# A change to a kernel

A Trainium2 kernel in raw Bass. Each change is traced through the code before it is run; then its result is given, and at the end why.

## The inputs

From the reference program:

~~~python
D_MODEL = 1024
BATCH = 1
SEQ = 256
DEPTH = 1
POOL_WINDOWS = (2, 4, 8, 16)
N_POOL_GROUPS = len(POOL_WINDOWS)
POOL_WIDTH = D_MODEL // 2
POOL_GROUP = POOL_WIDTH // N_POOL_GROUPS
N_HEADS = 4
HEAD_DIM = D_MODEL // 16
V_HEAD_DIM = 2 * HEAD_DIM
QK_WIDTH = N_HEADS * 2 * HEAD_DIM
ATTN_WIDTH = N_HEADS * V_HEAD_DIM
Q_BLOCK = 128
OFF_POOL = 0
OFF_Q = OFF_POOL + POOL_WIDTH
OFF_K = OFF_Q + QK_WIDTH
OFF_V = OFF_K + QK_WIDTH
OFF_GP = OFF_V + ATTN_WIDTH
OFF_GA = OFF_GP + D_MODEL
IN_WIDTH = OFF_GA + D_MODEL
N_GROUPS = 4
EXPERTS_PER_GROUP = 8
N_EXPERTS = N_GROUPS * EXPERTS_PER_GROUP
TOP_K = 2
D_EXPERT = D_MODEL // 2
ROW_BLOCK = 512
EPS = 1e-6
DEPTH_2 = 2
NUM_MIXERS = 4
RMS_EPS = 1e-6
ROPE_THETA = 500000.0
ATTN_BLOCK = 128
SSM_D_INNER = 2 * D_MODEL
SSM_HEAD_DIM = 64
SSM_N_HEADS = SSM_D_INNER // SSM_HEAD_DIM
SSM_D_STATE = 128
SSM_N_GROUPS = 8
SSM_CONV = 4
SSM_CHUNK = 128
SSM_BC_DIM = SSM_N_GROUPS * SSM_D_STATE
SSM_DT_MIN = 0.001
SSM_DT_MAX = 0.1
def setup_inputs(seed=0):
    out = dict(first_inputs(seed))
    for name, value in second_inputs(seed + 1).items():
        if name != "x":
            out[name + "_2"] = value
    return out
def setup_inputs(seed=0):
    import zlib
    import numpy as np
    out = dict(_drawn_inputs(seed))
    spreads = {}
    factors = {'q_norm_g': 3.627,
     'k_norm_g': 5.664,
     'lambda_k1': 8.0,
     'lambda_q2': 8.0,
     'subln_g': 6.114,
     'b_router_group': 5.578,
     'b_router_expert': 3.218,
     'norm_w_2': 2.897,
     'final_norm_w_2': 2.869,
     'ssm_conv_b_2': 3.236,
     'ssm_D_2': 7.093,
     'ssm_norm_w_2': 4.241,
     'mla_q_norm_w_2': 8.0,
     'mla_kv_norm_w_2': 8.0}
    for name, (base, spread) in spreads.items():
        noise = np.random.default_rng([zlib.crc32(name.encode()), seed]).standard_normal(out[name].shape)
        drawn = base * np.exp(spread * noise) if base else spread * noise
        out[name] = __import__('jax').numpy.asarray(drawn.astype(out[name].dtype))
    for name, factor in factors.items():
        out[name] = (out[name] * factor).astype(out[name].dtype)
    return out
~~~

## The kernel

This version passes the check below. Parts that the changes do not touch are left out, as marked.

~~~python
import math
from contextlib import ExitStack
import numpy as np
import concourse.bass as bass
from concourse import mybir
F32 = mybir.dt.float32
F32R = mybir.dt.float32r
BF16 = mybir.dt.bfloat16
I32 = mybir.dt.int32
ALU = mybir.AluOpType
ACT = mybir.ActivationFunctionType
AX_X = mybir.AxisListType.X
P = 128
T = 256
NB = T // P
# ... lines 16 to 29 left out
SG, SR, SP_, SN = 8, 4, 64, 128
SH = SG * SR
CONV = 4
# ... lines 33 to 79 left out
PARAM_WIDTHS = dict(
    g1=KT, g2=KT, gs=KT, gm=KT, pool_scale=4, qg=1, kg=1, subln=1, lam=4 * HD1, router_b=NG + NE,
    conv_w=32 * CONV, conv_b=32, dt_b=SH, a_log=SH, d_skip=SH, ssm_g=16, cq_g=3, ckv_g=2,
# ... lines 83 to 88 left out
def program(nc, weights, params, consts, x, final_g, out, cmap, stages="1ESM"):
    NCONST = sum(w for _, w in cmap.values())
    ctx = ExitStack()
    with ctx:
        def sbuf(name, shape, dt=F32):
            return ctx.enter_context(nc.sbuf_tensor(name, shape, dt))
        ring = sbuf("ring", [P, RING, UNIT])
        w_hi, w_lo = sbuf("w_hi", [P, WBUFS, PIECE], F32R), sbuf("w_lo", [P, WBUFS, PIECE], F32R)
        x_hi, x_lo = sbuf("x_hi", [P, 16, T], F32R), sbuf("x_lo", [P, 16, T], F32R)
        a_hi, a_lo = sbuf("a_hi", [P, 2 * SH], F32R), sbuf("a_lo", [P, 2 * SH], F32R)
        neg_hi, neg_lo = sbuf("neg_hi", [P, 2 * SH], F32R), sbuf("neg_lo", [P, 2 * SH], F32R)
        upto, ones = sbuf("upto_r", [P, P], F32R), sbuf("ones_r", [P, P], F32R)
        con = sbuf("con", [P, NCONST])
# ... lines 102 to 108 stand in the diff
            o, w = cmap[name]
            return con[:, o:o + w]
        def C16(name):
            return C(name).bitcast(BF16)
        def PR(name):
            o, w = PARAMS[name]
            return par[:, o:o + w]
# ... lines 116 to 123 left out
        def buf(at, *shape):
            return view(work, at, *shape)
        def three(ap, b):
            return ap.rearrange("p (a b) -> p a b", b=b)
# ... lines 128 to 130 left out
        def S(name):
            if name not in sems:
                sems[name] = ctx.enter_context(nc.semaphore(name))
            return sems[name]
# ... lines 135 to 147 left out
        def is_filled(ins, name):
            ins.then_inc(filled[where[name][0]], 1)
            piece_at[name] = len(last_use)
        def wait_filled(e, name):
            e.wait_ge(filled[where[name][0]], where[name][1])
        def is_drained(ins, name):
            ins.then_inc(drained[where[name][0]], 1)
        def wait_drained(e, name):
            e.wait_ge(drained[where[name][0]], where[name][1])
        def tile(name):
            return bank[where[name][0]]
        def chain(e, name):
            n = [0]
            def link(ins):
                n[0] += 1
                ins.then_inc(S(name), 1)
                e.wait_ge(S(name), n[0])
# ... lines 165 to 169 left out
        piece_at, hi_at = {}, {}
# ... lines 171 to 176 left out
        first_b = PIECES_A if "1" in stages else 0
        first_m = first_b + (PIECES_S if "S" in stages else 0)
        pairs_known = S("pairs_known")
# ... lines 180 to 185 stand in the diff
        A_v, A_sig = buf(5184, NB, 512), buf(6208, KT, 2, T)
        A_sq, A_o, A_gt = buf(10304, 8, T), buf(10304, NB, 512), buf(11328, 2, 512)
        A_pl, A_dT = buf(12352, 2, 4 * (UPAD + T)), buf(14528, 4, T)
# ... lines 189 to 194 left out
        E_y = buf(7424, 2, 512)
        XW = PASSES * NE + 2
        E_rank, E_w = buf(8448, NB, XW), buf(8448 + 2 * XW, NB, XW)
# ... lines 198 to 204 stand in the diff
        S_dt, S_dtT = buf(14604, 12, 64), buf(15372, T)[0:SH, :]
        S_tri = [x_[:, 0:4, :].rearrange("p (a b) t -> p a (b t)", a=2) for x_ in (x_hi, x_lo)]
        S_xdt, S_xde = buf(15372, 2, 256), buf(15884, 256)
        S_Bt, S_st, S_yo, S_xd = buf(16140, SG, P), buf(17164, 2, 256), buf(17676, 256), buf(17932, 256)
# ... lines 209 to 216 left out
        def splitter(e, limit, split):
            done = [0]
            def until(n):
                while done[0] <= min(n, limit[0] - 1):
                    split(done[0])
                    done[0] += 1
            return until
        def conv_silu(j, act):
            act.wait_ge(S("conv_sum"), j + 1)
# ... lines 226 to 232 left out
                dst = S_xsT[:, (j - 16) % 3, :]
            nc.scalar.activation(dst, S_cv[:, j % 3, :], ACT.Silu).then_inc(S("conv_out"), 1)
        def xs_out(j, await_tile):
# ... lines 236 to 241 stand in the diff
            def next_piece():
                n = len(last_use)
                pe.wait_ge(split_lo, n + 1)
# ... lines 245 to 255 left out
            def xpart(k, lo=0, hi=T):
                return [x_[:, k, lo:hi] for x_ in (x_hi, x_lo)]
# ... lines 258 to 479 left out
            if "S" in stages:
                norm_T("n3", S_xn)
                norm_T_wait("n3")
                nm, n = "dtT", next_piece()
                t = new_tile(pe, nm)
                for k in range(KT):
                    m = products(t[0:SH, 0:T], wpart(n, k * SH, SH), xpart(k), k == 0, k == KT - 1)
                is_filled(m, nm)
                piece_used(nm)
                def turn_xs(j):
                    n = f"xsT{j}"
                    t = new_tile(pe, n)
                    pe.wait_ge(S("conv_out"), 16 + j + 1)
                    for b in range(NB):
                        m = pe.transpose(t[:, b * P:b * P + P], S_xsT[:, j % 3, b * P:b * P + P], ident)
                    is_filled(m, n)
                for j in range(32):
                    channel_tile(f"xbc{j}")
                    if j == 0:
                        n = "dt"
                        t = new_tile(pe, n)
                        wait_drained(pe, "dtT")
                        for b in range(NB):
                            m = pe.transpose(t[:, b * SH:(b + 1) * SH], S_dtT[:, b * P:b * P + P],
                                             ident[0:SH, 0:SH])
# ... lines 505 to 517 left out
                is_filled(pe.matmul(t[:, 64:96], C("ones"), av[:, 0:SH], start=True, stop=True), n)
# ... lines 519 to 528 left out
                def decays(i):
                    g, c = divmod(i, 2)
                    n = f"seg{i}"
                    t = new_tile(pe, n)
                    pe.matmul(t[:, :], C16("ident16"), C16("future").unsqueeze(1).to_broadcast([P, SR, P]), start=True,
                              stop=False, skip_group_check=True)
                    hs = slice(c * SH + g * SR, c * SH + (g + 1) * SR)
                    for a in (neg_hi, neg_lo):
                        pe.matmul(t[:, :], upto[:, :], a[:, hs].unsqueeze(2).to_broadcast([P, SR, P]),
# ... lines 538 to 547 left out
                def mixes(i):
                    g, c = divmod(i, 2)
                    n = f"yd{i}"
# ... lines 551 to 564 left out
                        m = pe.matmul(t[:, 256:512], S_CT[:, g, P:T], S_st[:, g % 2, :], start=True, stop=True)
                    is_filled(m, n)
                for i in range(2 * SG + 1):
                    if i < 2 * SG:
# ... lines 569 to 578 stand in the diff
                                             S_xs[:, b, (2 * i + k) * P:(2 * i + k + 1) * P], ident)
                    is_filled(m, n)
                for i in range(8):
                    wait_drained(pe, f"yT{i}")
# ... lines 583 to 675 left out
        def _(act):
# ... lines 677 to 685 left out
            until = splitter(act, limit, split_high)
            def await_tile(name):
                until(piece_at[name] + 2)
                wait_filled(act, name)
# ... lines 690 to 694 left out
            def high_tiles(tag, gain, tiles, n_per, k0):
                for i in range(tiles):
                    n = f"{tag}{i}"
                    await_tile(n)
# ... lines 699 to 707 left out
            def take(name, dst, src, func=ACT.Copy, **kw):
                await_tile(name)
                is_drained(nc.scalar.activation(dst, src, func, **kw), name)
# ... lines 711 to 713 left out
            if "1" in stages:
                norm_stats("n1", A_xn)
                act.wait_ge(S("lam_dot"), 1)
                nc.scalar.activation(lamv[:, 2:4], lamv[:, 0:2], ACT.Exp).then_inc(S("lam_exp"), 1)
# ... lines 718 to 730 left out
                for i in range(4):
                    n = f"sq{i}"
                    await_tile(n)
                    is_drained(nc.scalar.activation(A_sq[:, 2 * i:2 * i + 2, :], three(tile(n)[:, :], T), ACT.Sqrt,
                                                    bias=eps, scale=1.0 / HD1), n)
                def exps(h):
                    for m_ in range(2):
                        n = f"s{h}_{m_}"
                        await_tile(n)
# ... lines 740 to 743 left out
                        nc.scalar.activation(A_p[:, 2 * (h % 2) + m_, 0:P], tile(n)[:, 0:P], ACT.Exp,
                                             bias=mx[:, q:q + 1], accum_out=sm[:, q:q + 1])
                        is_drained(nc.scalar.activation(A_p[:, 2 * (h % 2) + m_, P:384], tile(n)[:, P:384], ACT.Exp,
                                                        bias=mx[:, q + 1:q + 2], accum_out=sm[:, q + 1:q + 2]), n)
# ... lines 748 to 751 left out
                for g in range(4):
                    n = f"pw{g}"
                    await_tile(n)
                    hi_at[n] = high(x_hi[:, 8 + g, :], tile(n)[:, 0:T], scale=PR("pool_scale")[:, g:g + 1])
                for h in range(H1):
                    for b in range(NB):
                        act.wait_ge(drained[where[f"o{h}"][0]], where[f"o{h}"][1])
                        m = nc.scalar.activation(A_junk[:, 4 * b + h, :], A_o[:, b, h * P:h * P + P], ACT.Square,
                                                 accum_out=ss[:, b * 4 + h:b * 4 + h + 1])
                link(m)
                nc.scalar.activation(rt[:, 0:8], ss[:, 0:8], ACT.Sqrt, bias=eps, scale=1.0 / P)\
                    .then_inc(S("o_rt"), 1)
                for i in range(2):
                    n = f"oT{i}"
                    await_tile(n)
                    hi_at[n] = high(x_hi[:, 12 + 2 * i:14 + 2 * i, :], three(tile(n)[:, :], T), scale=sg08)
                for j in range(KT):
                    until(piece_at[f"up{j}"] + 2)
                    act.wait_ge(S("mix_sum"), j + 1)
                    hi_at["mix", j] = high(x_hi[:, j, :], A_m32[:, j % 4, :])
                until(PIECES_A)
            if "E" in stages:
# ... lines 774 to 780 left out
                nc.scalar.activation(gap, gap, ACT.Exp).then_inc(S("route_exp"), 1)
# ... lines 782 to 784 left out
                with act.Fori(0, rounds) as it:
                    for two in range(2):
# ... lines 787 to 790 left out
                        nc.scalar.activation(E_hdT, three(Dk[:, :], P), ACT.Copy).then_inc(S("hdt_out"), 1)
# ... lines 792 to 796 left out
            if "S" in stages:
                if "E" in stages:
                    act.wait_ge(S("moe_taken"), 4)
                limit[0] = first_b + PIECES_S
                norm_stats("n3", S_xn)
                V = lambda k: S_dt[:, k, :]
                until(first_b + 1)
                high_tiles("n3_T", PR("gs"), 4, 2, 0)
                until(piece_at["dt"] + 2)
                act.wait_ge(S("dt_abs"), 1)
                link(nc.scalar.activation(V(3), V(2), ACT.Exp, scale=-1.0))
                link(nc.scalar.activation(V(11)[:, 0:SH], PR("a_log"), ACT.Exp))
                nc.scalar.activation(V(4), V(3), ACT.Ln, bias=1.0).then_inc(S("dt_ln"), 1)
                act.wait_ge(S("pad_zero"), 1)
                for j in range(32):
                    n = f"xbc{j}"
                    src = tile(n)[:, 0:T]
                    await_tile(n)
                    if j >= 3:
                        act.wait_ge(S("conv_out"), j - 2)
                    ch = (j + 16) % 32
                    nc.scalar.activation(S_raw[:, j % 3, 3:3 + T], src, ACT.Copy)
                    is_drained(nc.scalar.activation(S_cv[:, j % 3, :], src, ACT.Identity,
                                                    scale=PR("conv_w")[:, ch * CONV + 3:ch * CONV + 4],
                                                    bias=PR("conv_b")[:, ch:ch + 1]), n)
                    if j >= 1:
                        conv_silu(j - 1, act)
                conv_silu(31, act)
                for c in range(4):
                    for b in range(NB):
                        n = f"z{c}_{b}"
                        take(n, S_z[:, b, c * 512:(c + 1) * 512], tile(n)[:, :], ACT.Silu)
                until(piece_at["acum"] + 2)
                def tri_low(i):
                    g, c = divmod(i, 2)
                    if i >= 2:
                        wait_filled(act, f"seg{i - 2}")
                    for r in range(SR):
                        h = c * SH + g * SR + r
# ... lines 836 to 841 stand in the diff
                tri_low(1)
                act.wait_ge(S("acum_out"), 1)
                nc.scalar.activation(V(8), V(5), ACT.Exp).then_inc(S("decay_exp"), 1)
                for i in range(2 * SG):
                    g, c = divmod(i, 2)
                    n = f"seg{i}"
                    await_tile(n)
                    if i >= 2:
                        wait_drained(act, f"cb{i - 2}")
                    is_drained(nc.scalar.activation(S_E[:, i % 2, :], tile(n)[:, :], ACT.Exp), n)
                    if i + 2 < 2 * SG:
                        tri_low(i + 2)
# ... lines 854 to 866 stand in the diff
                for c in range(2):
                    for b in range(NB):
                        wait_drained(act, f"so{c}_{b}")
            if "M" in stages:
                limit[0] = first_m + PIECES_M
                norm_stats("n4", M_xn)
                until(first_m + 1)
                high_tiles("n4_T", PR("gm"), 4, 2, 0)
                for b in range(NB):
                    n = f"cq{b}"
                    await_tile(n)
                    nc.scalar.activation(M_cq[:, b, :], tile(n)[:, 0:MQL], ACT.Copy)
                    is_drained(nc.scalar.activation(M_junk[:, b, 0:MQL], tile(n)[:, 0:MQL], ACT.Square,
                                                    accum_out=ss[:, b:b + 1]), n)
                for b in range(NB):
                    n = f"ckv{b}"
                    await_tile(n)
                    nc.scalar.activation(M_ckv[:, b, :], tile(n)[:, 0:MKVL], ACT.Copy)
                    is_drained(nc.scalar.activation(M_junk[:, 2 + b, 0:MKVL], tile(n)[:, 0:MKVL], ACT.Square,
                                                    accum_out=ss[:, 2 + b:3 + b]), n)
                wait_drained(act, "ckv1")
                wait_drained(act, "cq1")
                nc.scalar.activation(rt[:, 0:2], ss[:, 0:2], ACT.Sqrt, bias=eps, scale=1.0 / MQL)
                nc.scalar.activation(rt[:, 2:4], ss[:, 2:4], ACT.Sqrt, bias=eps, scale=1.0 / MKVL)\
                    .then_inc(S("lat_rt"), 1)
                for i in range(MH // 2):
                    take(f"mz{i}", M_z[:, 2 * i:2 * i + 2, :], three(tile(f"mz{i}")[:, :], T), ACT.Silu)
                high_tiles("ckvT", PR("ckv_g"), 1, 2, ckv0)
                high_tiles("cqT", PR("cq_g"), 2, 2, cq0)
                for i in range(MH // 2):
                    take(f"kn{i}", M_kn[:, 2 * i:2 * i + 2, :], three(tile(f"kn{i}")[:, :], T))
                def q_copy(i):
                    take(f"qn{i}", M_qn[:, 2 * (i % 2):2 * (i % 2) + 2, :], three(tile(f"qn{i}")[:, :], T))
                def o_high(h):
                    until(piece_at[f"mo{h}"] + 2)
                    wait_drained(act, f"mo{h}")
                    hi_at["g", h] = high(x_hi[:, h, :], M_z[:, h, :])
                q_copy(0)
                for h in range(MH):
                    n = f"ms{h}"
                    await_tile(n)
# ... lines 908 to 911 left out
                    nc.scalar.activation(M_p[:, h % 3, 0:P], tile(n)[:, 0:P], ACT.Exp, scale=MSCALE,
                                         bias=mx[:, q:q + 1], accum_out=sm[:, q:q + 1])
                    is_drained(nc.scalar.activation(M_p[:, h % 3, P:384], tile(n)[:, P:384], ACT.Exp, scale=MSCALE,
                                                    bias=mx[:, q + 1:q + 2], accum_out=sm[:, q + 1:q + 2]), n)
# ... lines 916 to 923 left out
                until(first_m + PIECES_M)
# ... lines 925 to 935 left out
        def _(dve):
# ... lines 937 to 944 left out
            until = splitter(dve, limit, split_low)
            def await_tile(name):
                until(piece_at[name] + 2)
                wait_filled(dve, name)
# ... lines 949 to 952 left out
            def low_tiles(tag, gain, tiles, n_per, k0):
                for i in range(tiles):
                    n = f"{tag}{i}"
                    await_tile(n)
# ... lines 957 to 962 left out
                    is_drained(m, n)
# ... lines 964 to 969 left out
            def norm_out(tag, dst, gain):
                for i in range(KT // 2):
                    n = f"{tag}_T{i}"
                    wait_filled(dve, n)
                    is_drained(v.tensor_tensor(dst[:, 2 * i:2 * i + 2, :], three(tile(n)[:, :], T),
                                               PR(gain)[:, 2 * i:2 * i + 2].unsqueeze(2).to_broadcast([P, 2, T]),
                                               ALU.mult), n)
            def residual(tag):
                for c in range(2):
                    for b in range(NB):
                        n = f"{tag}{c}_{b}"
                        await_tile(n)
                        dst = res[:, b, c * 512:(c + 1) * 512]
                        is_drained(v.tensor_tensor(dst, tile(n)[:, :], dst, ALU.add), n)
# ... lines 984 to 989 left out
            if "1" in stages:
# ... lines 991 to 1005 left out
                for j in range(8):
                    n = f"qk{j}"
                    await_tile(n)
                    is_drained(v.tensor_copy(A_qk[:, j, :], tile(n)[:, 0:T]), n)
# ... lines 1010 to 1027 left out
                def maxima(h):
                    for m_ in range(2):
                        n = f"s{h}_{m_}"
                        await_tile(n)
# ... lines 1032 to 1036 left out
                def combine(h):
# ... lines 1038 to 1049 left out
                    v.scalar_tensor_tensor(out=A_a[:, h % 2, P:384], in0=p1[:, P:384], scalar=sm[:, q + 3:q + 4],
                                           in1=p0[:, P:384], op0=ALU.mult, op1=ALU.add).then_inc(S("a_ready"), 1)
                def probs_out(h):
                    n = f"at{h}"
                    await_tile(n)
                    if h >= 2:
                        wait_filled(dve, f"o{h - 2}")
                    is_drained(v.tensor_copy(A_aT[:, h % 2, :], tile(n)[:, 0:384]), n)
                def o_out(h):
                    n = f"o{h}"
                    await_tile(n)
                    is_drained(v.tensor_copy(A_o[:, :, h * P:h * P + P], three(tile(n)[:, 0:T], P)), n)
# ... lines 1062 to 1069 left out
                for g in range(4):
                    n = f"pw{g}"
                    await_tile(n)
                    is_drained(low(n, x_lo[:, 8 + g, :], tile(n)[:, 0:T], PR("pool_scale")[:, g:g + 1],
# ... lines 1074 to 1080 left out
                for i in range(2):
                    n = f"oT{i}"
                    await_tile(n)
                    sl = slice(12 + 2 * i, 14 + 2 * i)
                    is_drained(low(n, x_lo[:, sl, :], three(tile(n)[:, :], T), sg08, x_hi[:, sl, :], hi_at[n]), n)
# ... lines 1086 to 1089 left out
                for j in range(KT):
                    n = f"up{j}"
                    await_tile(n)
                    if j >= 2:
                        dve.wait_ge(S("mix_sum"), j - 1)
                    is_drained(v.tensor_tensor(three(A_gt[:, j % 2, :], T), three(tile(n)[:, :], T), A_sig[:, j, :, :],
# ... lines 1096 to 1100 left out
            if "E" in stages:
# ... lines 1102 to 1114 left out
                is_drained(v.tensor_tensor(lg, three(tile(n)[:, 0:NB * NL], NL),
# ... lines 1116 to 1134 left out
                v.tensor_tensor(mem, e1, e2, ALU.add).then_inc(S("member_ready"), 1)
# ... lines 1136 to 1154 left out
                is_drained(v.tensor_reduce(cm, cnt, AX_X, ALU.max), n)
# ... lines 1156 to 1163 left out
                link(v.tensor_reduce(cf[:, 3:4], cf[:, 0:3], AX_X, ALU.add))
# ... lines 1165 to 1167 left out
                g2 = PR("g2")
                def picks(e):
                    bc = [P, NB, 2, SLOTS]
                    v.tensor_tensor(E_S.rearrange("p b (j s) -> p b j s", s=SLOTS),
                                    C("slot").unsqueeze(1).unsqueeze(1).to_broadcast(bc),
                                    E_rank[:, :, e].unsqueeze(3).to_broadcast(bc), ALU.is_equal)\
                        .then_inc(S("pick_ready"), 1)
                def weighted(e):
                    bc = [P, NB, 2, SLOTS]
                    v.tensor_tensor(E_SW.rearrange("p b (j s) -> p b j s", s=SLOTS),
                                    E_S.rearrange("p b (j s) -> p b j s", s=SLOTS),
                                    E_w[:, :, e].unsqueeze(3).to_broadcast(bc), ALU.mult)\
                        .then_inc(S("weight_ready"), 1)
                def tokens_out(half, sem):
                    v.tensor_tensor(E_xe[:, 4 * half:4 * half + 4, :], three(A[:, :], P),
                                    g2[:, 4 * half:4 * half + 4].unsqueeze(2).to_broadcast([P, 4, P]), ALU.mult)\
# ... lines 1184 to 1213 left out
            if "S" in stages:
# ... lines 1215 to 1217 left out
                norm_apply("n3", S_xn)
                v.tensor_copy(upto[:, :], C("upto"))
                v.tensor_copy(ones[:, :], C("ones"))
                low_tiles("n3_T", PR("gs"), 4, 2, 0)
                v.memset(S_raw[:, :, 0:3], 0.0).then_inc(S("pad_zero"), 1)
                V = lambda k: S_dt[:, k, :]
                n = "dtT"
                await_tile(n)
                is_drained(v.tensor_copy(S_dtT, tile(n)[0:SH, 0:T]), n)
                n = "dt"
                await_tile(n)
                is_drained(v.tensor_tensor(three(V(0), SH), three(tile(n)[:, 0:64], SH),
                                           PR("dt_b").unsqueeze(1).to_broadcast([P, NB, SH]), ALU.add), n)
                wait_drained(dve, n)
                link(v.tensor_scalar(V(2), V(0), -1.0, None, ALU.mult))
                v.tensor_tensor(V(2), V(2), V(0), ALU.max).then_inc(S("dt_abs"), 1)
                dve.wait_ge(S("dt_abs"), 1)
                link(v.tensor_scalar(V(0), V(0), 0.0, None, ALU.max))
                until(piece_at["xbc0"] + 1)
                dve.wait_ge(S("dt_ln"), 1)
                link(v.tensor_scalar(V(5), V(3), 1.0, None, ALU.add))
                link(v.tensor_scalar(V(5), V(5), 1.0, None, ALU.subtract))
                link(v.tensor_scalar(V(6), V(5), 0.0, None, ALU.is_equal))
                link(v.tensor_tensor(V(5), V(5), V(6), ALU.add))
                link(v.reciprocal(V(5), V(5)))
                link(v.tensor_tensor(V(5), V(5), V(4), ALU.mult))
                link(v.tensor_tensor(V(5), V(5), V(6), ALU.add))
                link(v.tensor_tensor(V(5), V(5), V(3), ALU.mult))
                link(v.tensor_tensor(V(0), V(0), V(5), ALU.add))
                v.scalar_tensor_tensor(out=three(V(1), SH), in0=three(V(0), SH), scalar=-1.0,
                                       in1=V(11)[:, 0:SH].unsqueeze(1).to_broadcast([P, NB, SH]),
                                       op0=ALU.mult, op1=ALU.mult).then_inc(S("a_decay"), 1)
                dve.wait_ge(S("a_decay"), 1)
                v.tensor_copy(a_hi[:, :], V(1)).then_inc(S("a_decay"), 1)
                dve.wait_ge(S("a_decay"), 2)
                v.tensor_tensor(a_lo[:, :], V(1), a_hi[:, :].bitcast(F32), ALU.subtract).then_inc(S("a_decay"), 1)
                dve.wait_ge(S("a_decay"), 3)
                for a, neg in ((a_hi, neg_hi), (a_lo, neg_lo)):
                    v.tensor_scalar(neg[:, :], a[:, :].bitcast(F32), -1.0, None, ALU.mult).then_inc(S("a_decay"), 1)
                for j in range(32):
                    ch = (j + 16) % 32
                    until(piece_at[f"xbc{j}"] + 2)
                    wait_drained(dve, f"xbc{j}")
                    for k in range(3):
                        m = v.scalar_tensor_tensor(out=S_cv[:, j % 3, :], in0=S_raw[:, j % 3, k:k + T],
                                                   scalar=PR("conv_w")[:, ch * CONV + k:ch * CONV + k + 1],
                                                   in1=S_cv[:, j % 3, :], op0=ALU.mult, op1=ALU.add)
                        if k < 2:
                            link(m)
                    m.then_inc(S("conv_sum"), 1)
                    if j >= 18:
                        xs_out(j - 18, await_tile)
                xs_out(14, await_tile)
                xs_out(15, await_tile)
                for c in range(4):
                    until(piece_at[f"z{c}_1"])
                n = "acum"
                await_tile(n)
                ac = tile(n)
                v.tensor_copy(V(5)[:, 0:SH], ac[:, SH:2 * SH])
                link(v.tensor_scalar(V(7), ac[:, 0:64], -1.0, None, ALU.mult))
                is_drained(v.tensor_tensor(V(5)[:, SH:64], ac[:, 64:96], V(7)[:, 0:SH], ALU.add), n)
                dve.wait_ge(drained[where[n][0]], where[n][1])
                v.tensor_copy(V(6), V(5)).then_inc(S("acum_out"), 1)
                for i in range(2):
                    n = f"Bt{i}"
                    wait_filled(dve, n)
                    is_drained(v.tensor_copy(S_Bt[:, 4 * i:4 * i + 4, :], three(tile(n)[:, :], P)), n)
                def m_mul(i):
                    n = f"cb{i}"
                    await_tile(n)
                    wait_drained(dve, f"seg{i}")
                    if i >= 2:
                        wait_filled(dve, f"yd{i - 2}")
                    m = v.tensor_tensor(three(S_M[:, i % 2, :], P), three(S_E[:, i % 2, :], P),
                                        tile(n)[:, 0:P].unsqueeze(1).to_broadcast([P, SR, P]), ALU.mult)
                    is_drained(m, n)
                def y_add(i):
                    g, c = divmod(i, 2)
                    n = f"yd{i}"
                    wait_filled(dve, n)
                    dst = S_xs[:, c, g * 256:(g + 1) * 256]
                    dve.wait_ge(S("xd_ready"), i + 1)
                    if c == 1:
                        ea = V(8)[:, g * SR:(g + 1) * SR].unsqueeze(2).to_broadcast([P, SR, SP_])
                        link(v.tensor_tensor(three(S_yo, SP_), three(tile(n)[:, 256:512], SP_), ea, ALU.mult))
                        link(v.tensor_tensor(dst, S_yo, S_xd, ALU.add))
                        link(v.tensor_tensor(dst, tile(n)[:, 0:256], dst, ALU.add))
                    else:
                        link(v.tensor_tensor(dst, tile(n)[:, 0:256], S_xd, ALU.add))
                    is_drained(v.tensor_tensor(dst, dst, S_z[:, c, g * 256:(g + 1) * 256], ALU.mult), n)
                for i in range(2 * SG + 1):
                    if i < 2 * SG:
                        m_mul(i)
                    if i >= 1:
# ... lines 1313 to 1322 stand in the diff
                limit[0] = first_m + PIECES_M
                norm_apply("n4", M_xn)
                low_tiles("n4_T", PR("gm"), 4, 2, 0)
                rope = three(C("rope"), T)
                def rotate(n, k):
                    await_tile(n)
                    is_drained(v.tensor_tensor(three(M_rt[:, k, :], T), three(tile(n)[:, :], T), rope, ALU.mult), n)
# ... lines 1330 to 1335 left out
                until(piece_at["cq0"] + 1)
                until(piece_at["ckv0"] + 2)
                dve.wait_ge(S("lat_rt"), 1)
                rotate("kr", 1)
                link(v.reciprocal(rs[:, 0:4], rt[:, 0:4]))
                for b in range(NB):
                    v.tensor_scalar(M_ckv[:, b, :], M_ckv[:, b, :], rs[:, 2 + b:3 + b], None, ALU.mult)\
                        .then_inc(S("lat_norm"), 1)
                    v.tensor_scalar(M_cq[:, b, :], M_cq[:, b, :], rs[:, b:b + 1], None, ALU.mult)\
                        .then_inc(S("lat_norm"), 1)
                for i in range(MH // 2):
                    until(piece_at[f"mz{i}"] + 2)
                low_tiles("ckvT", PR("ckv_g"), 1, 2, ckv0)
                low_tiles("cqT", PR("cq_g"), 2, 2, cq0)
                for j in range(4):
                    for b in range(NB):
                        n = f"mv{j}_{b}"
                        await_tile(n)
                        is_drained(v.tensor_copy(M_v[:, b, j * 512:(j + 1) * 512], tile(n)[:, :]), n)
                def m_max(h):
                    n = f"ms{h}"
                    await_tile(n)
# ... lines 1358 to 1370 left out
                def m_pT(h):
                    n = f"mpt{h}"
                    await_tile(n)
                    if h >= 2:
                        wait_filled(dve, f"mo{h - 2}")
                    is_drained(v.tensor_copy(M_pT[:, h % 2, :], tile(n)[:, 0:384]), n)
                def m_o(h):
                    n = f"mo{h}"
                    await_tile(n)
                    is_drained(v.tensor_tensor(M_z[:, h, :], tile(n)[:, 0:T], M_z[:, h, :], ALU.mult), n)
                def g_low(h):
                    dve.wait_ge(S("x_high"), hi_at["g", h])
                    v.tensor_tensor(x_lo[:, h, :], M_z[:, h, :], x_hi[:, h, :].bitcast(F32), ALU.subtract)\
# ... lines 1384 to 1410 left out
        def _(pool):
            g_ = nc.gpsimd
            if "1" in stages:
                W = UPAD + T
                for g, w in enumerate(POOL_WINDOWS):
                    wait_drained(pool, f"u{g}")
                    src, d = A_u[:, g, :], 1
                    for k in range(g + 1):
# ... lines 1419 to 1424 left out
                        m = g_.tensor_tensor(dst[:, lo:W], src[:, lo:W], src[:, lo - d:W - d], ALU.add)
                        m.then_inc(S("pool_part"), 1)
                        src, d = dst, 2 * d
                for j in range(KT):
# ... lines 1429 to 1431 left out
                    g_.tensor_tensor(A_m32[:, j % 4, :], A_gt[:, j % 2, 0:T], A_gt[:, j % 2, T:2 * T], ALU.add)\
                        .then_inc(S("mix_sum"), 1)
            if "S" in stages:
# ... lines 1435 to 1438 left out
                def tri_high(i):
                    g, c = divmod(i, 2)
                    if i >= 2:
                        wait_filled(pool, f"seg{i - 2}")
                    hs = slice(c * SH + g * SR, c * SH + (g + 1) * SR)
                    g_.tensor_tensor(three(S_tri[0][:, i % 2, :], P), C("upto").unsqueeze(1).to_broadcast([P, SR, P]),
                                     a_hi[:, hs].bitcast(F32).unsqueeze(2).to_broadcast([P, SR, P]), ALU.mult)\
# ... lines 1446 to 1449 left out
                for i in range(2 * SG):
                    g, c = divmod(i, 2)
                    xs = three(S_xs[:, c, g * 256:(g + 1) * 256], SP_)
                    if i >= 2:
                        wait_filled(pool, f"yd{i - 2}")
                    hs = slice(c * SH + g * SR, c * SH + (g + 1) * SR)
                    g_.tensor_tensor(three(S_xdt[:, i % 2, :], SP_), xs,
                                     S_dt[:, 0, hs].unsqueeze(2).to_broadcast(bc), ALU.mult)\
                        .then_inc(S("xdt_ready"), 1)
                    if c == 0:
# ... lines 1460 to 1464 left out
                        g_.tensor_tensor(three(S_xde, SP_), three(S_xdt[:, i % 2, :], SP_),
                                         S_dt[:, 8, SH + g * SR:SH + (g + 1) * SR].unsqueeze(2).to_broadcast(bc),
                                         ALU.mult).then_inc(S("xde_ready"), 1)
                    if i >= 1:
                        wait_drained(pool, f"yd{i - 1}")
                    g_.tensor_tensor(three(S_xd, SP_), xs,
                                     PR("d_skip")[:, g * SR:(g + 1) * SR].unsqueeze(2).to_broadcast(bc), ALU.mult)\
# ... lines 1472 to 1477 stand in the diff
                for i in range(MH // 2):
                    wait_drained(pool, f"qr{i}")
                    if i >= 2:
                        wait_filled(pool, f"ms{2 * i - 3}")
                    g_.tensor_tensor(M_qr[:, i % 2, :], M_rt[:, i % 2, 0:T], M_rt[:, i % 2, T:512], ALU.add)\
# ... lines 1483 to 1537 left out
def pack(inp):
# ... lines 1539 to 1562 left out
    before = np.stack(pieces)
# ... lines 1564 to 1601 left out
    after = np.stack(pieces)
# ... lines 1603 to 1606 left out
    parts = dict(
# ... lines 1608 to 1612 left out
        conv_w=f("ssm_conv_w_2")[0].T.reshape(32, P, CONV).transpose(1, 0, 2).reshape(P, -1),
# ... lines 1614 to 1635 left out
~~~

## The check

Each version is built for the chip and then run in the instruction-level simulator with its race detector on. The run must end, and the outputs must be finite and agree with the reference within bounds. A version can fail by a data race, a semaphore race, a deadlock, NaN or inf, wrong values, a read of memory that it has not written, or a refusal by the build. The simulator fills memory that was never written with NaN and refuses most reads of bytes that still belong to an earlier tile.

## Change 1, to the kernel above

~~~diff
--- before.py
+++ after.py
@@ -102,7 +102,7 @@
         par = sbuf("par", [P, NPARAM])
         res = sbuf("res", [P, NB, D])
         work = sbuf("work", [P, 18496])
-        small = sbuf("small", [P, 96])
+        small = sbuf("small", [P, 112])
         more32 = sbuf("more32", [1, 1], I32)
         bank = [ctx.enter_context(nc.psum_tensor(f"bank{b}", [P, 512], F32)) for b in range(8)]
         def C(name):
@@ -180,6 +180,7 @@
         ss, rt, rs = small[:, 0:16], small[:, 16:32], small[:, 32:48]
         lamv, neglam = small[:, 48:52], small[:, 52:53]
         mx, sm = small[:, 56:72], small[:, 72:88]
+        rs2 = small[:, 96:112]
         qg8 = small[:, 88:89]
         sg08 = small[:, 89:90]
         A_xn, A_u, A_qk = buf(0, NB, D), buf(2048, 4, UPAD + T), buf(3136, 8, T)
@@ -198,7 +199,6 @@
         E_t = 9000
         S_xn = buf(4096, NB, D)
         S_BT, S_CT = buf(0, SG, T), buf(2048, SG, T)
-        S_junk = buf(0, 16, T)
         S_xs, S_z = buf(4096, NB, 2048), buf(8192, NB, 2048)
         S_raw, S_cv, S_xsT = buf(12288, 3, 260), buf(13068, 3, T), buf(13836, 3, T)
         S_E, S_M = buf(12288, 2, 512), buf(13312, 2, 512)
@@ -236,6 +236,10 @@
             n = f"xsT{j}"
             await_tile(n)
             is_drained(nc.vector.tensor_copy(S_xs[:, :, j * P:j * P + P], three(tile(n)[:, 0:T], P)), n)
+        def y_scale(engine, g):
+            y = S_xs[:, :, g * 256:(g + 1) * 256]
+            k = rs2[:, g:2 * SG:SG].unsqueeze(2).to_broadcast([P, NB, 256])
+            return engine.tensor_tensor(y, y, k, ALU.mult)
         block = ctx.enter_context(nc.Block())
         @block.tensor
         def _(pe):
@@ -569,10 +573,10 @@
                         decays(i)
                     if i >= 1:
                         mixes(i - 1)
-                pe.wait_ge(S("y_norm"), NB)
                 for i in range(8):
                     n = f"yT{i}"
                     t = new_tile(pe, n)
+                    pe.wait_ge(S(("y_even", "y_odd")[i % 2]), i // 2 + 1)
                     for k in range(2):
                         for b in range(NB):
                             m = pe.transpose(t[:, k * T + b * P:k * T + b * P + P],
@@ -836,6 +840,12 @@
                         m = nc.scalar.activation(S_tri[1][:, i % 2, r * P:r * P + P], C("upto"), ACT.Copy,
                                                  scale=a_lo[:, h:h + 1].bitcast(F32))
                     m.then_inc(S("tri_lo"), 1)
+                def square(i):
+                    g, c = divmod(i, 2)
+                    wait_drained(act, f"yd{i}")
+                    junk = x_hi[:, 4 + i, :] if i < 12 else x_lo[:, i - 8, :]
+                    return nc.scalar.activation(junk, S_xs[:, c, g * 256:(g + 1) * 256], ACT.Square,
+                                                accum_out=ss[:, c * SG + g:c * SG + g + 1])
                 act.wait_ge(S("a_decay"), 5)
                 wait_filled(act, "z3_1")
                 tri_low(0)
@@ -854,13 +864,10 @@
                     if c == 0:
                         wait_filled(act, f"st{g}")
                         is_drained(nc.scalar.activation(S_st[:, g % 2, :], tile(f"st{g}")[:, 0:256], ACT.Copy), f"st{g}")
-                for i in range(2 * SG):
-                    wait_drained(act, f"yd{i}")
-                for i in range(2 * SG):
-                    g, c = divmod(i, 2)
-                    m = nc.scalar.activation(S_junk[:, i, :], S_xs[:, c, g * 256:(g + 1) * 256], ACT.Square,
-                                             accum_out=ss[:, c * SG + g:c * SG + g + 1])
-                link(m)
+                    if i >= 2:
+                        square(i - 2)
+                square(2 * SG - 2)
+                link(square(2 * SG - 1))
                 nc.scalar.activation(rt[:, :], ss[:, :], ACT.Sqrt, bias=eps, scale=1.0 / 256).then_inc(S("y_rt"), 1)
                 high_tiles("yT", PR("ssm_g"), 8, 2, 0)
                 until(first_b + PIECES_S)
@@ -1313,10 +1320,9 @@
                         y_add(i - 1)
                 dve.wait_ge(S("y_rt"), 1)
                 link(v.reciprocal(rs[:, :], rt[:, :]))
-                for c in range(NB):
-                    y8 = three(S_xs[:, c, :], 256)
-                    v.tensor_tensor(y8, y8, rs[:, c * SG:(c + 1) * SG].unsqueeze(2).to_broadcast([P, SG, 256]),
-                                    ALU.mult).then_inc(S("y_norm"), 1)
+                v.tensor_copy(rs2, rs).then_inc(S("y_rs"), 1)
+                for g in range(0, SG, 2):
+                    y_scale(v, g).then_inc(S("y_even"), 1)
                 low_tiles("yT", PR("ssm_g"), 8, 2, 0)
                 residual("so")
             if "M" in stages:
@@ -1472,6 +1478,9 @@
                         .then_inc(S("xd_ready"), 1)
                     if i + 2 < 2 * SG:
                         tri_high(i + 2)
+                pool.wait_ge(S("y_rs"), 1)
+                for g in range(1, SG, 2):
+                    y_scale(g_, g).then_inc(S("y_odd"), 1)
             if "M" in stages:
                 wait_drained(pool, "kr")
                 g_.tensor_tensor(M_kr, M_rt[:, 1, 0:T], M_rt[:, 1, T:512], ALU.add).then_inc(S("krope_ready"), 1)
~~~

### Trace

1. The diff, hunk by hunk.
 - `small` grows from 96 to 112 fp32 columns, 64 bytes per partition.
 - `rs2 = small[:, 96:112]` is a new name on the new columns.
 - `S_junk` (work columns 0 to 4095) goes.
 - `y_scale(engine, g)` multiplies `S_xs[:, :, g*256:(g+1)*256]` in place by `rs2[:, g:2*SG:SG]`, broadcast to [P, 2, 256].
 - PE: the single wait on `y_norm` becomes a wait per `yT{i}` on `y_even` or `y_odd`.
 - ACT: `square(i)` writes junk into `x_hi` slots 4 to 15 or `x_lo` slots 4 to 7, and a sum into `ss`.
 - ACT: squares run inside the segment loop, two trips late; the two old loops go.
 - DVE: `rs` is copied to `rs2` with an increment of `y_rs`; even groups are scaled with increments of `y_even`.
 - Pool: waits `y_rs`, then scales odd groups with increments of `y_odd`.

2. Storage and indices of `rs2`. Named columns of `small` in the printed lines end at 89:90, so 96:112 overlaps none of them. With SG = 8 the slice `g:16:8` selects columns g and g+8, which are c=0 and c=1, matching `ss[:, c * SG + g:c * SG + g + 1]`. The y view is [P, 2, 256] and k has the same shape. Both DVE and Pool handle SBUF operands in fp32 here. This closes.

3. PE counts. `y_even` receives increments for g = 0, 2, 4, 6 and `y_odd` for 1, 3, 5, 7. `yT0` waits `y_even` >= 1, `yT1` waits `y_odd` >= 1, `yT6` waits `y_even` >= 4, `yT7` waits `y_odd` >= 4. The transposes read columns `(2 * i + k) * P`, which is group i exactly. Each semaphore has one incrementing engine, so no wait can be met by a foreign increment. Closed by `i // 2 + 1`.

4. Could `square` block ACT in a cycle? Trip i=2 on ACT runs `await_tile("seg2")`, the exponential, `tri_low(4)`, the `st1` copy, then `square(0)`, which waits for `yd0` to drain. DVE drains `yd0` in `y_add(0)`, in its trip 1 after `m_mul(1)`. `m_mul(1)` needs `seg1` drained, which ACT did in trip 1. PE issues `mixes(0)` after `decays(1)`, and the `tri_low(1)` for it was issued before the loop. `st0` was copied in trip 0. Pool's `xd_ready` for 0 needs nothing later from ACT in the printed lines. Middle trip i=9 waits for `yd7`; it needs `decays(8)` on PE, whose `tri_low(8)` came in trip 6, and `seg8` drained in trip 8. Last trip i=15 waits for `yd13`; `square(14)` and `square(15)` follow the loop, when all segments are drained. The waits point backwards each time. The splits needed by `await_tile` of `cb{i}` appear not to go past those made for `seg{i}`; the bodies of `split_high` and `split_low` are left out. No cycle is visible.

5. The junk writes. For i = 0 to 11 the slot is `x_hi[:, 4 + i, :]`, 4 to 15; for i = 12 to 15 it is `x_lo[:, i - 8, :]`, 4 to 7. `S_tri` uses slots 0 to 3 of both, so it is untouched. Slots 4 to 7 were the normalised input read by the xbc and z matmuls; ACT passed `wait_filled(act, "z3_1")`, and the Trainium skill (TensorE) says matmuls complete in program order, so the earlier reads are over. The `dt` and xbc products precede z3_1 in that PE program as far as printed. Later, `high_tiles("yT", ...)` overwrites `x_hi` after `link(square(2 * SG - 1))`, and DVE writes `x_lo` only after `y_rt`. Junk is 256 wide and the source is 256 wide. The F32R output is a dtype ACT already writes through `high`, and the accumulator goes to the fp32 `ss`. Whether the builder has a check on that pairing is not in the printed lines, and nothing there suggests a refusal.

6. Does `square(i)` see final data? `y_add(i)` ends with the multiply by `S_z`, carried by `is_drained(...)`, and `square(i)` waits for that drain. The slice read, block c and group g, is the one written. The squares fill distinct columns of `ss`; the final `link` precedes the `Sqrt` that reads them. Removing the old list of `wait_drained` calls loses nothing, because each square carries its own.

7. Pool. `pool.wait_ge(S("y_rs"), 1)` precedes its reads of `rs2`, and the increment sits on the copy that writes `rs2`. DVE's writes and ACT's squares of `S_xs` precede through `y_rt`, which DVE waited for. Pool's odd groups are disjoint from DVE's even groups. Ordered.

8. DVE's own use of `rs2`. The lines in order are `link(v.reciprocal(rs[:, :], rt[:, :]))`, then `v.tensor_copy(rs2, rs).then_inc(S("y_rs"), 1)`, then `y_scale(v, g).then_inc(S("y_even"), 1)` with g = 0. `link` increments and then waits, so the copy sees a finished `rs`. Question: what makes the first multiply see a finished `rs2`? The copy increments `y_rs`, but the only wait on `y_rs` is Pool's. Between the copy and the multiply there is no `dve.wait_ge`, and `y_scale` contains no wait. The multiply with g=0 reads columns 96 and 104, both written by the copy directly before it.

9. Is in-order issue enough? The Trainium skill on the Vector engine states that the drain after each op does not make a same-engine read-after-write safe, measured with no semaphore between two consecutive DVE ops, and that a semaphore or an intervening op removes the stale read. The rest of this DVE program behaves accordingly: `v.tensor_copy(a_hi[:, :], V(1)).then_inc(S("a_decay"), 1)` is followed by `dve.wait_ge(S("a_decay"), 2)` before `a_hi` is read. The removed code read `rs` straight after `link`, so it was ordered; the new copy moved the read to a location whose write is not waited for. The suspicion stands: an unordered write and read of `small[:, 96:112]` on DVE.

10. Remaining places. Trips g = 2, 4, 6 also read `rs2` with no wait. `low_tiles("yT", ...)` awaits PE tiles, which follow `y_even` and `y_odd`, so nothing else is open there. In the M stage `rs` is rewritten by DVE well after Pool's reads, which use `rs2`.

11. Weighing. No deadlock, count error or bad index appears. The one fault is the missing wait between the copy into `rs2` and `y_scale(v, 0)`, present on every schedule since both sit back to back on DVE. The race detector should report it before any value is compared. On a chip a stale `rs2` could be the consequence, but the unordered pair is the first report. The forecast is a data race.

Verdict before the run: it fails with a data race (chance of passing: 5 in 100).

### Result

The version failed with a data race.

~~~text
RaceCondition: Single-core race (core 0)
READ(small) without proper synchronization with prior op WRITE(small) which is DVE instruction #624, but this READ is only synchronized with DVE instructions through #623.
Prior Instruction I-7544 : DVE TensorCopy wait:S[dve_own]>=180 out=[dt.float32@small_set+96:[[112, 128], [1, 16]]] in=[dt.float32@small_set+32:[[112, 128], [1, 16]]]  update:S[y_rs]++1
Current Instruction I-7545 : DVE TensorTensor out=[dt.float32@work_set+4096:[[18496, 128], [2048, 2], [1, 256]]] in=[dt.float32@work_set+4096:[[18496, 128], [2048, 2], [1, 256]], dt.float32@small_set+96:[[112, 128], [8, 2], [0, 256]]] op=AluOpType.mult  update:S[y_even]++1
~~~

## Trying a fix

Step 8 found this fault. DVE #624 (I-7544) writes `small` columns 96 to 111, and I-7545 reads columns 96 and 104 with DVE synchronized only through #623. A repair must supply a DVE wait on `y_rs` before the first `y_scale`; it covers all four even groups.

~~~diff
--- before.py
+++ after.py
@@ -1322,4 +1322,5 @@
                 link(v.reciprocal(rs[:, :], rt[:, :]))
                 v.tensor_copy(rs2, rs).then_inc(S("y_rs"), 1)
+                dve.wait_ge(S("y_rs"), 1)
                 for g in range(0, SG, 2):
                     y_scale(v, g).then_inc(S("y_even"), 1)
~~~

The wait makes the copy complete before any even group reads `rs2`. Its count of 1 is met by the copy alone, which precedes it on DVE, so no cycle appears; Pool's wait is unchanged. No storage is added. The remaining risk is a second fault hidden behind the first report, such as the squares' junk in `x_hi` and `x_lo` against earlier readers in left-out lines. The printed waits order those, so passing is likely. Chance of passing: 88 in 100.

The patched version passed the check.

The run confirms that the added wait clears the reported race and that nothing behind it fails this check; the patched version was not run on a chip. The patch cures the fault: DVE waits only for its own copy, and the split between DVE and Pool stays. The forecast's "The printed waits order those" speaks of readers in left-out lines, so it was partly a guess. The "must" in "A repair must supply a DVE wait on `y_rs`" is too strict: the even groups on DVE could instead read `rs`, which the wait inside `link` already orders, and leave `rs2` to Pool. That form was not run.

## Why change 1 failed

The rule comes from the Trainium skill on the Vector engine, and the message reports a breach of it: issue order and the drain between two DVE operations do not make a same-engine read-after-write safe.

Before the change, the scaling read `rs` directly after `link(v.reciprocal(rs[:, :], rt[:, :]))`, and the wait inside `link` ordered that read.

On a chip the hazard is real: the skill reports stale reads measured on trn2 between consecutive DVE operations with no semaphore. Whether this 16-column copy would lose that race is not run.

The trace in hindsight. The forecast was right, by the reported cause; steps 8 and 9 decided it. Step 4 leaned on the left-out bodies of `split_high` and `split_low`, and said so; the patched version ended without a deadlock, which agrees with it. Step 5 left open a builder check on the F32R output with an accumulator. The failing run settles that, since the version was built and reached `y_scale`, which waits through `y_rt` for the squares. Step 10's trips g = 2, 4, 6 are covered by the same added wait, since it stands before the loop. The stale consequence in step 11 is not shown by any run.

To carry over. When a change makes one DVE instruction write what a later DVE instruction reads, check that DVE waits between them for that write to complete, or has an explicit drain there; another engine's wait alone does not order that read.
